# A change to a kernel

A Trainium2 kernel in Tile for eight cores. Each change is traced through the code before it is run; then its result is given, and at the end why.

## The inputs

From the reference program:

~~~python
D_MODEL = 2048
BATCH = 1
SEQ = 512
DEPTH = 1
PLE_DIM = 256
MIX_WIDTH = D_MODEL
LRU_WIDTH = MIX_WIDTH // 2
LRU_BLOCKS = 16
LRU_BLOCK_DIM = LRU_WIDTH // LRU_BLOCKS
CONV_WIDTH = 4
LRU_C = 8.0
HEAD_DIM = 64
N_HEADS = (MIX_WIDTH - LRU_WIDTH) // HEAD_DIM
N_KV = 4
HEADS_PER_KV = N_HEADS // N_KV
KV_W = N_KV * HEAD_DIM
CMP_LEN = 32
CMP_STRIDE = 16
CMP_HIDDEN = 256
SEL_BLOCK = 64
N_SELECT = 16
N_LOCAL_FORCED = 2
WINDOW = 512
Q_BLOCK = 128
SEL_Q_CHUNK = 32
N_BUCKETS = 32
MAX_DISTANCE = 128
D_FF = 4 * D_MODEL
NORM_EPS = 1e-6
NEG_INF = -1e30
FORCE_SCORE = 1e4
IN_SIZES = (LRU_WIDTH, LRU_WIDTH, N_HEADS * HEAD_DIM, KV_W, KV_W, KV_W, KV_W, KV_W, KV_W, 3 * N_HEADS)
IN_DIM = sum(IN_SIZES)
SPLIT_POINTS = tuple(int(v) for v in np.cumsum(IN_SIZES)[:-1])
kernel_name = "hymba_rglru_nsa_hybrid_layer"
~~~

The reference program's inputs, by name, type and shape, before any split over the cores:

~~~text
x: bfloat16 [1, 512, 2048]
p: bfloat16 [1, 1, 512, 256]
norm_mix_pre: bfloat16 [1, 2048]
norm_mix_post: bfloat16 [1, 2048]
norm_mlp_pre: bfloat16 [1, 2048]
norm_mlp_post: bfloat16 [1, 2048]
w_in: bfloat16 [1, 2048, 4656]
conv_w: bfloat16 [1, 4, 1024]
conv_b: bfloat16 [1, 1024]
lru_wa: bfloat16 [1, 16, 64, 64]
lru_ba: bfloat16 [1, 16, 64]
lru_wx: bfloat16 [1, 16, 64, 64]
lru_bx: bfloat16 [1, 16, 64]
lru_lambda: bfloat16 [1, 1024]
cmp_pe_k: bfloat16 [1, 32, 64]
cmp_w1_k: bfloat16 [1, 2048, 256]
cmp_w2_k: bfloat16 [1, 256, 64]
cmp_pe_v: bfloat16 [1, 32, 64]
cmp_w1_v: bfloat16 [1, 2048, 256]
cmp_w2_v: bfloat16 [1, 256, 64]
rel_bias: bfloat16 [32, 16]
gnorm_lru: bfloat16 [1, 1024]
gnorm_nsa: bfloat16 [1, 1024]
w_out: bfloat16 [1, 2048, 2048]
mlp_w1: bfloat16 [1, 2048, 8192]
mlp_w2: bfloat16 [1, 8192, 2048]
ple_gate: bfloat16 [1, 2048, 2048]
ple_proj: bfloat16 [1, 256, 2048]
~~~

## The kernel

This version passes the check below. Parts that the changes do not touch are left out, as marked.

~~~python
import math
import numpy as np
import ml_dtypes
import concourse.bass as bass
import concourse.tile as tile
from concourse.libnrt import PhysicalAddress, get_dma_mask_from_physical, logical_to_physical_core_id
from concourse import mybir
BF = mybir.dt.bfloat16
I32 = mybir.dt.int32
ET = mybir.EngineType
F32 = mybir.dt.float32
ALU = mybir.AluOpType
AF = mybir.ActivationFunctionType
AX = mybir.AxisListType
S = 512
D = 2048
KT = 16
NB = 32
EPS = 1e-6
NEG = -1e30
GC = 0.7978845608028654
RADIX = 16
NREV = 992
# ... lines 24 to 45 left out
def _bucket(n):
    if n < 16:
        return n
    v = 16 + int(math.log(n / 16.0) / math.log(8.0) * 16)
    return min(v, 31)
def _onehot_col(dist):
    col = np.zeros(33, np.float32)
    if dist < 0:
        col[32] = 1.0
        return col
    b = _bucket(dist)
    col[b] += 1.0
    col[31] -= 1.0
    return col
# ... lines 60 to 76 left out
def kernel(tc, ins, outs):
    nc = tc.nc
    V, A, G, T_, SP = nc.vector, nc.scalar, nc.gpsimd, nc.tensor, nc.sync
# ... lines 80 to 88 left out
    NV = 383 + NREV
    vec_d = nc.dram_tensor("vec_scratch", [2, NV], BF)
    from contextlib import ExitStack
    es = ExitStack()
    with es:
        def pool(name, bufs=1):
            return es.enter_context(tc.sbuf_pool(name=name, bufs=bufs))
        cst = pool("cst")
        R1, R2, R3, R4, R5, R6 = (pool(f"R{i}") for i in range(1, 7))
        wk = pool("wk")
        rot = pool("rot", 2)
        psA = es.enter_context(tc.psum_pool(name="psA", bufs=2))
        psS = es.enter_context(tc.psum_pool(name="psS", bufs=4))
        psO = es.enter_context(tc.psum_pool(name="psO", bufs=2))
        es.enter_context(tc.manual_schedule(engines={ET.PE, ET.Activation, ET.DVE, ET.Pool, ET.SP}))
        def mm(shape, name="mm"):
            return psA.tile(shape, F32, tag="mm", name=name)
        def after(dma, ins):
            tc.add_manual_dep(dma.ins, ins.ins.name,
                              mybir.DependencyInfo(mybir.DependencyClass.Sync, mybir.DependencyReason.DATA),
                              reason="load order")
        xst = [R1.tile([128, 4, 512], BF, offset=4096 * i, name=f"xst{i}") for i in range(4)]
        xT = [R1.tile([128, 4, S], BF, offset=16384 + 4096 * i, name=f"xT{i}") for i in range(4)]
        wu = [R2.tile([128, 8, 128], BF, offset=2048 * i, name=f"wu{i}") for i in range(2)]
        wgz = [R2.tile([128, 8, 128], BF, offset=4096 + 2048 * i, name=f"wgz{i}") for i in range(2)]
        cols = [("a", 256, 128), ("q", 384, 128), ("v", 640, 70)]
        wz = {}
        for nm, o, w in cols:
            wz[nm] = R2.tile([128, KT, w], BF, offset=o * KT * 2, name="wz_" + nm)
        cw1 = R2.tile([128, 32, 256], BF, offset=24832, name="cw1")
        oh = R3.tile([33, NV], BF, offset=0, name="oh")
        vrow = R3.tile([2, NV], BF, offset=2752, name="vrow")
        pst = cst.tile([128, 4, 256], BF, name="pst")
        wout = R6.tile([128, KT, 256], BF, offset=0, name="wout")
        wproj = cst.tile([128, 2, 256], BF, name="wproj")
        yl = R5.tile([128, 8, S], BF, offset=0, name="yl")
        yn = [R5.tile([128, 8, 256], BF, offset=8192 + 4096 * i, name=f"yn{i}") for i in range(2)]
        perm = cst.tile([128, 3, 128], BF, name="perm")
        ident, jrev, pswap = perm[:, 0, :], perm[:, 1, :], perm[:, 2, :]
        cf = cst.tile([128, 2], F32, name="cf")
        ones_f = cst.tile([128, 128], BF, name="ones_f")
        ones_b = cst.tile([128, 1], BF, name="ones_b")
        vst = cst.tile([32, 128], BF, name="vst")
        tab = cst.tile([33, 2], BF, name="tab")
        wab = cst.tile([128, 2, 128], BF, name="wab")
        qz = wk.tile([128, 4, S], BF, name="qz")
        vst0 = cst.tile([16, 128], BF, name="vst0")
        vst1 = cst.tile([3, 128], BF, name="vst1")
        hn = cst.tile([128, 4], F32, name="hn")
        vtok = wk.tile([128, 2, 4, 65], BF, name="vtok")
        V.memset(vtok[:], 1.0)
        vcs = wk.tile([32, 65], BF, name="vcs")
# ... lines 141 to 146 left out
        up = wk.tile([128, S + 3], F32, name="up")
        V.memset(up[:, 0:3], 0.0)
        kcT = wk.tile([128, 31], BF, name="kcT")
        V.memset(kcT[:], 0.0)
        sel = cst.tile([128, 2, 32], BF, name="sel")
        kS = wk.tile([128, S], BF, name="kS")
        kW = wk.tile([128, S], BF, name="kW")
# ... lines 154 to 156 left out
        def ld(out_, in_, us, dep=None):
            d = SP.dma_start(out=out_, in_=in_)
            tot = 0.0
            for prev, u in reversed(inflight):
                if tot >= 2.5:
                    after(d, prev)
                    break
                tot += u
            inflight.append((d, us))
            if dep is not None:
                after(d, dep)
            return d
        def ldw(nm, dst0, col, w):
            ld(wz[nm][:, :, dst0:dst0 + w], win[:, :, bass.ds(col, w)], 2.9 if w == 128 else 1.4)
        wabst = cst.tile([128, 2, 64], BF, name="wabst")
        pest = cst.tile([32, 128], BF, name="pest")
# ... lines 173 to 183 left out
        G.dma_start(out=vst[4:5, :], in_=ins["conv_b"][:, :])
        G.dma_start(out=vst[7:8, :], in_=ins["lru_lambda"][:, :])
        G.dma_start(out=vst[5:6, :], in_=ins["lru_ba"][0].rearrange("(o a) b -> o (a b)", o=1))
        G.dma_start(out=vst[6:7, :], in_=ins["lru_bx"][0].rearrange("(o a) b -> o (a b)", o=1))
        for j, nm in enumerate(("lru_wa", "lru_wx")):
            G.dma_start(out=wabst[:, j, :], in_=ins[nm][0].rearrange("b i j -> (b i) j"))
        G.dma_start(out=vst[8:9, :], in_=ins["gnorm_lru"][:, :])
        G.dma_start(out=pest[:, 0:64], in_=ins["cmp_pe_v"][0])
        G.dma_start(out=pest[:, 64:128], in_=ins["cmp_pe_k"][0])
        G.dma_start(out=vst1[0:1, :], in_=ins["gnorm_nsa"][:, :])
        G.dma_start(out=vst1[1:3, :], in_=ins["norm_mlp_pre"][0].rearrange("(a b) -> a b", b=128))
        G.dma_start(out=cf[:], in_=f_d[:, :])
        G.memset(qz[:], 0.0)
        G.memset(kS[64:128], 0.0)
        G.memset(kW[0:64], 0.0)
# ... lines 199 to 201 left out
        c16 = cst.tile([128, 1], F32, name="c16")
        G.memset(c16[:], 0.0625)
        G.tensor_copy(sel[:], ident[:, 0:2].unsqueeze(2).to_broadcast([128, 2, 32]))
        ldw("a", 0, grp * 64 + 3584 - par * 256, 64)
        ldw("a", 64, grp * 64 + 3072 + par * 1024, 64)
# ... lines 207 to 215 left out
        cw2 = cst.tile([128, 2, 2, 64], BF, name="cw2")
# ... lines 217 to 219 left out
        def dram_ap(off, dims):
            return bass.AP(tensor=base.tensor, offset=off, ap=dims)
        bz = cst.tile([128, 2, 256], BF, name="bz")
        bc = cst.tile([128, 2, 56], BF, name="bc")
        gpre = cst.tile([128, 16], F32, name="gpre")
        pt = psS.tile([128, 8, 128], BF, tag="s", name="tpv")
        T_.transpose(pt[:, 0, 0:16], vst0[:, :], ident[0:16, 0:16])
        V.tensor_copy(gpre[:], pt[:, 0, 0:16])
        def bias_rows():
            o = 0
            while o < NV:
                n = min(512, NV - o)
                pv = psS.tile([128, S], F32, tag="s", name="pv")
                T_.matmul(pv[0:2, 0:n], tab[:], oh[:, o:o + n], start=True, stop=True)
                A.copy(vrow[:, o:o + n], pv[0:2, 0:n])
                o += n
        ssx = cst.tile([128, 16], F32, name="ssx")
        def u_mm(c, ps, w):
            for kk in range(4):
                k = c * 4 + kk
                T_.matmul(ps[:], w[k // 8][:, k % 8, :], xT[c][:, kk, :], start=(k == 0), stop=(k == KT - 1))
        vec = cst.tile([128, 16], F32, name="vec")
        peT = cst.tile([128, 32], BF, name="peT")
        cvw, cvb = vec[:, 0:4], vec[:, 4:5]
        gl, gn, gmlp = vec[:, 8:9], vec[:, 9:10], vec[:, 10:12]
        lv = cst.tile([128, 8], F32, name="lv")
        bah, bxh, c1h, c1 = lv[:, 0:1], lv[:, 1:2], lv[:, 2:3], lv[:, 3:4]
        def small_vectors():
            pt = psS.tile([128, 8, 128], BF, tag="s", name="tpv2")
            T_.transpose(pt[:, 0, 0:32], vst[:, :], ident[0:32, 0:32])
            V.tensor_copy(vec[:, 0:9], pt[:, 0, 0:9])
            V.tensor_scalar(out=lv[:, 4:5], in0=vec[:, 7:8], scalar1=-1.0, scalar2=None, op0=ALU.mult)
            V.tensor_scalar(out=lv[:, 0:2], in0=vec[:, 5:7], scalar1=0.5, scalar2=None, op0=ALU.mult)
            V.tensor_tensor(out=lv[:, 5:6], in0=lv[:, 4:5], in1=vec[:, 7:8], op=ALU.min)
            for j in range(2):
                for b in range(2):
                    V.tensor_copy(wab[b * 64:(b + 1) * 64, j, b * 64:(b + 1) * 64], wabst[b * 64:(b + 1) * 64, j, :])
        def rstd(dst, src, n, nm):
            sh = list(src.shape)
            v = rot.tile(sh, F32, tag="nv", name=nm + "_v")
            V.tensor_scalar(out=v[:], in0=src, scalar1=1.0 / n, scalar2=EPS, op0=ALU.mult, op1=ALU.add)
            G.tensor_tensor(out=dst, in0=v[:], in1=hn[:, 0:sh[1]], op=ALU.pow)
        def x_stats(c):
            for t in range(4):
                junk = rot.tile([128, 512], BF, tag="junk2", name="junk")
                acc = ssx[:, t * 4 + c:t * 4 + c + 1]
                if t == 3 and c < 3:
                    V.scalar_tensor_tensor(out=junk[:], in0=xst[c][:, t, :], scalar=1.0, in1=xst[c][:, t, :],
                                           op0=ALU.mult, op1=ALU.mult, accum_out=acc)
                else:
                    A.activation(junk[:], xst[c][:, t, :], AF.Square, accum_out=acc)
        def x_trans(c):
            for kk in range(4):
                k = c * 4 + kk
                pt = psS.tile([128, 8, 128], BF, tag="s", name="tpx")
                for t in range(4):
                    T_.transpose(pt[:, t, :], xst[c][:, t, kk * 128:(kk + 1) * 128], ident)
                V.tensor_scalar(out=xT[c][:, kk, :], in0=pt[:, 0:4].rearrange("p a b -> p (a b)"),
                                scalar1=gpre[:, k:k + 1], scalar2=None, op0=ALU.mult)
        s4 = cst.tile([128, 4], F32, name="s4")
        rx = cst.tile([128, 4], F32, name="rx")
        dg = wk.tile([128, 2, 4, 128], BF, name="dg")
        rxp = wk.tile([128, 4], BF, name="rxp")
        rxd = wk.tile([128, 2, 4], F32, name="rxd")
        Rx = cst.tile([128, S], F32, name="Rx")
        wflat = vtok[:].rearrange("p a b c -> p (a b c)")
        def zmm(nm, name, spare=False, ps=None, ks=range(KT)):
            if ps is None:
                ps = psS.tile([128, S], F32, tag="s", name=name) if spare else mm([128, S], name)
            for k in ks:
                T_.matmul(ps[:], wz[nm][:, k, :], xT[k // 4][:, k % 4, :], start=(k == 0), stop=(k == KT - 1))
            return ps
        groups = [list(range(8))]
        def gather(cc, sem, dst, src, pat):
            inc = cc.remote_dma_broadcast_einops(dst, src, remote_sem=sem, repeat=pat)
            cc.wait_inc(sem, inc, acquire=[dst])
        P3 = "R p f -> S p R f"
        def phys(arm, r):
            lc = arm.logical - arm.logical % 8 + r
            return PhysicalAddress.from_phys(logical_to_physical_core_id(lc, arm.node_id_4) % 128, node_id=arm.node_id_4)
        def route(a, b):
            return get_dma_mask_from_physical(a.phys, b.phys)
        def swap(c, sem, buf):
            for arm in tc.SwitchCoreId([ET.Pool], n=256):
                r = arm.logical % 8
                me, peer = phys(arm, r), phys(arm, r ^ 1)
                c.remote_dma(buf[:, r % 2], buf[:, r % 2], remote_sem=sem, pid=peer.pnc, routing_id=peer.rid,
                             dma_engine_mask=route(me, peer))
                c.wait_inc(sem, bin(route(peer, me)).count("1"), acquire=[buf[:]])
        pg = mm([128, S], "pg")
        for _ in range(5):
            T_.matmul(pg[:], wflat[:, 0:128], wflat[:, 0:S], start=True, stop=True)
        x_trans(0); x_stats(0)
        pu = mm([128, S], "pu")
        u_mm(0, pu, wu)
        for _ in range(2):
            T_.matmul(pg[:], wflat[:, 0:128], wflat[:, 0:S], start=True, stop=True)
        x_trans(1); x_stats(1)
        u_mm(1, pu, wu)
# ... lines 319 to 324 left out
        small_vectors()
        A.activation(lv[:, 6:7], lv[:, 5:6], AF.Exp)
        A.activation(lv[:, 7:8], lv[:, 6:7], AF.Ln, bias=1.0)
        bias_rows()
        G.dma_start(out=vec_d[:, :], in_=vrow[:])
        V.tensor_copy(rxp[:], rx[:])
        V.tensor_copy(rxd[:, 0], rxp[:])
        V.tensor_tensor(out=rxd[:, 1], in0=rx[:], in1=rxd[:, 0], op=ALU.subtract)
        for t in range(4):
            for r in range(2):
                V.tensor_scalar(out=dg[:, r, t, :], in0=ident, scalar1=rxd[:, r, t:t + 1], scalar2=None, op0=ALU.mult)
        za = zmm("a", "za", True, ks=range(11))
        pr = psS.tile([128, S], F32, tag="s", name="pr")
        for r in range(2):
            T_.matmul(pr[:], ones_f[:], dg[:, r].rearrange("p a b -> p (a b)"), start=(r == 0), stop=(r == 1))
        A.copy(Rx[:], pr[:])
        zmm("a", "za", ps=za, ks=range(11, KT))
        zs = R4.tile([128, 2, S], BF, offset=0, name="zs")
        vx = wk.tile([128, 2, 4, 64], BF, name="vx")
        kv = es.enter_context(ExitStack())
        ca = kv.enter_context(tc.collective(replica_groups=groups, sems=2, shared_outs=[zs[:], vx[:]], stream="kv"))
        V.tensor_tensor(out=zs[:, bass.ds(vpar, 1), :].rearrange("p a t -> p (a t)"), in0=za[:], in1=Rx[:], op=ALU.mult)
        swap(ca, ca.sems[0], zs)
        u_mm(2, pu, wu); u_mm(3, pu, wu)
        u_mm(2, pg, wgz); u_mm(3, pg, wgz)
        A.dma_start(out=bz[:], in_=dram_ap(0, [[1, 128], [NV, 2], [1, 256]]))
        for a in range(8):
            A.dma_start(out=bc[a * 16:(a + 1) * 16, :, 0:55], in_=dram_ap(383 + a, [[62, 16], [NV, 2], [1, 55]]))
        pt = psS.tile([128, 8, 128], BF, tag="s", name="tpv3")
        T_.transpose(pt[:, 0, 0:32], pest[:, :], ident[0:32, 0:32])
        T_.transpose(pt[:, 1, 0:3], vst1[:, :], ident[0:3, 0:3])
        V.tensor_tensor(out=up[:, 3:], in0=pu[:], in1=Rx[:], op=ALU.mult)
        xc = R1.tile([128, S], F32, offset=2048, name="xc")
        V.tensor_scalar(out=xc[:], in0=up[:, 3:], scalar1=cvw[:, 3:4], scalar2=cvb, op0=ALU.mult, op1=ALU.add)
        V.scalar_tensor_tensor(out=lv[:, 5:6], in0=lv[:, 4:5], scalar=0.0, in1=lv[:, 7:8], op0=ALU.max, op1=ALU.add)
        for j in range(3):
            V.scalar_tensor_tensor(out=xc[:], in0=up[:, j:j + S], scalar=cvw[:, j:j + 1], in1=xc[:],
                                   op0=ALU.mult, op1=ALU.add)
        xcb = wk.tile([128, S], BF, name="xcb")
        V.tensor_copy(xcb[:], xc[:])
        pq = zmm("q", "pq", True, ks=range(6))
        p_r = psS.tile([128, S], F32, tag="s", name="p_r")
        T_.matmul(p_r[:], wab[:, 0, :], xcb[:], start=True, stop=True)
        p_i = psS.tile([128, S], F32, tag="s", name="p_i")
        T_.matmul(p_i[:], wab[:, 1, :], xcb[:], start=True, stop=True)
        zmm("q", "pq", ps=pq, ks=range(6, KT))
        V.tensor_scalar(out=lv[:, 2:3], in0=lv[:, 5:6], scalar1=-4.0, scalar2=None, op0=ALU.mult)
        V.tensor_scalar(out=lv[:, 3:4], in0=lv[:, 5:6], scalar1=-8.0, scalar2=None, op0=ALU.mult)
        V.tensor_copy(peT[:], pt[:, 0, 0:32])
        V.tensor_copy(vec[:, 9:12], pt[:, 1, 0:3])
        gz = R1.tile([128, S], F32, offset=4096, name="gz")
        V.tensor_tensor(out=gz[:], in0=pg[:], in1=Rx[:], op=ALU.mult)
        tcb = wk.tile([128, S], BF, name="tcb")
        lo, hi = slice(0, 64), slice(64, 128)
        def pick(dst, ps_, odd):
            V.tensor_copy(dst[ps_, :], zs[ps_, odd, :])
        pick(tcb, lo, 1); pick(tcb, hi, 0)
        blk = wk.tile([128, 32, 31], BF, name="blk")
        tview = bass.AP(tensor=tcb[:].tensor, offset=tcb[:].offset, ap=[list(tcb[:].ap[0]), [1, 32], [16, 31]])
        V.tensor_tensor(out=blk[:], in0=tview, in1=peT[:].unsqueeze(2).to_broadcast([128, 32, 31]), op=ALU.add)
        tr = R1.tile([128, S], F32, offset=6144, name="tr")
        A.activation(tr[:], p_r[:], AF.Tanh, scale=0.5, bias=bah)
        ti = R1.tile([128, S], F32, offset=8192, name="ti")
        A.activation(ti[:], p_i[:], AF.Tanh, scale=0.5, bias=bxh)
        g2 = R1.tile([128, S], F32, offset=10240, name="g2")
        A.activation(g2[:], gz[:], AF.Square)
        la = R1.tile([128, S], F32, offset=12288, name="la")
        A.activation(la[:], tr[:], AF.Exp, scale=c1h, bias=c1h)
        A.activation(tr[:], tr[:], AF.Exp, scale=c1, bias=c1)
        qsb = wk.tile([128, S], BF, name="qsb")
        V.scalar_tensor_tensor(out=qsb[:], in0=pq[:], scalar=0.125, in1=Rx[:], op0=ALU.mult, op1=ALU.mult)
        pick(kS, lo, 0); pick(kW, hi, 1)
        V.tensor_copy(qz[0:64, 2, :], qsb[0:64, :])
        V.tensor_copy(qz[64:128, 1, :], qsb[64:128, :])
        V.tensor_scalar(out=tr[:], in0=tr[:], scalar1=1.0 - 2.0 ** -24, scalar2=-1.0, op0=ALU.min, op1=ALU.mult)
        V.scalar_tensor_tensor(out=ti[:], in0=ti[:], scalar=1.0, in1=xc[:], op0=ALU.add, op1=ALU.mult)
        sg = wk.tile([128, 4, 6], F32, name="sg")
        rxh = wk.tile([128, 4], F32, name="rxh")
        V.tensor_scalar(out=rxh[:], in0=rx[:], scalar1=0.5, scalar2=None, op0=ALU.mult)
        pvs = {}
        def v_mm(t):
            pv = psS.tile([128, S], F32, tag="s", name="pvt")
            pvs[t] = pv
            for k in range(KT):
                T_.matmul(pv[:, 0:70], xT[k // 4][:, k % 4, t * 128:(t + 1) * 128], wz["v"][:, k, :],
                          start=(k == 0), stop=(k == KT - 1))
        def v_ev(t):
            pv = pvs[t]
            V.tensor_scalar(out=vx[:, bass.ds(vpar, 1), t, :].rearrange("p a d -> p (a d)"), in0=pv[:, 0:64],
                            scalar1=rx[:, t:t + 1], scalar2=None, op0=ALU.mult)
            V.tensor_scalar(out=sg[:, t, :], in0=pv[:, 64:70], scalar1=rxh[:, t:t + 1], scalar2=None, op0=ALU.mult)
        hcb = wk.tile([128, 2, 2, 31], BF, name="hcb")
        phk = mm([128, 2, 31], "phk")
        phv = mm([128, 2, 31], "phv")
        def cmp_hidden():
            for m in range(2):
                for l in range(32):
                    T_.matmul(phk[:, m, :], cw1[64:128, l, m * 128:(m + 1) * 128], blk[64:128, l, :],
                              start=(l == 0), stop=(l == 31))
                    T_.matmul(phv[:, m, :], cw1[0:64, l, m * 128:(m + 1) * 128], blk[0:64, l, :],
                              start=(l == 0), stop=(l == 31))
        pqs = psS.tile([128, S], F32, tag="s", name="pqs")
        T_.matmul(pqs[:], pswap, qsb[:], start=True, stop=True)
        A.copy(qz[0:64, 3, :], pqs[0:64, :])
        A.copy(qz[64:128, 0, :], pqs[64:128, :])
        cmp_hidden()
        V.tensor_scalar(out=g2[:], in0=g2[:], scalar1=0.044715, scalar2=1.0, op0=ALU.mult, op1=ALU.add)
        V.tensor_tensor(out=g2[:], in0=g2[:], in1=gz[:], op=ALU.mult)
        A.activation(g2[:], g2[:], AF.Tanh, scale=GC)
        A.activation(tr[:], tr[:], AF.Sqrt, scale=0.0625, bias=c16[:])
        G.tensor_tensor(out=ti[:], in0=ti[:], in1=tr[:], op=ALU.mult)
        for t in range(4):
            v_mm(t)
        for t in range(4):
            v_ev(t)
        swap(ca, ca.sems[1], vx)
        kv.close()
        A.activation(sg[:], sg[:], AF.Tanh)
        V.scalar_tensor_tensor(out=gz[:], in0=g2[:], scalar=1.0, in1=gz[:], op0=ALU.add, op1=ALU.mult)
        ylo = wk.tile([128, S], BF, name="ylo")
        hg = [R4.tile([128, 8, 2, 256], BF, offset=8192 * i, name=f"hg{i}") for i in range(2)]
        cc1 = es.enter_context(ExitStack())
        ssl = cst.tile([128, 8, 4], F32, name="ssl")
        ssn = [cst.tile([128, 8, 2], F32, name=f"ssn{i}") for i in range(2)]
        sso = [cst.tile([128, 8, 2], F32, name=f"sso{i}") for i in range(2)]
        ssh = [cst.tile([128, 8, 2], F32, name=f"ssh{i}") for i in range(2)]
        cc = cc1.enter_context(tc.collective(
            replica_groups=groups, sems=10,
            shared_outs=[t[:] for t in [yl, ssl, *yn, *ssn, *sso, *hg]]))
        semi = iter(cc.sems)
        ylg = wk.tile([128, S], BF, name="ylg")
        nmx = [R1.tile([128, 128], BF, offset=29696 + 256 * t, name=f"nmx{t}") for t in range(4)]
        mTc = [R1.tile([128, 256], BF, offset=30720 + 512 * i, name=f"mTc{i}") for i in range(2)]
        for m_ in (*nmx, *mTc):
            G.memset(m_[:], 0.0)
        V.tensor_tensor_scan(tr[:], la[:], ti[:], 0.0, ALU.mult, ALU.add)
        G.tensor_tensor(out=ylo[:], in0=tr[:], in1=gz[:], op=ALU.mult)
        G.tensor_tensor(out=ylg[:], in0=ylo[:], in1=gl.to_broadcast([128, S]), op=ALU.mult)
        gather(cc, next(semi), yl[:], ylg[:], P3)
        ysq = wk.tile([128, S], BF, name="ysq")
        wo_v = ins["w_out"][0].rearrange("(k p) c -> p k c", p=128)
        ld(pst[:], ins["p"][0, 0].rearrange("(t p) c -> p t c", p=128), 0.8)
        ld(wproj[:], ins["ple_proj"][0].rearrange("(k p) c -> p k c", p=128), 0.4)
        ld(wout[:, 0:8], wo_v[:, 0:8], 1.6)
        ld(wout[:, 8:16], wo_v[:, 8:16], 1.6)
        xo = cst.tile([128, 4, 256], BF, name="xo")
        ld(xo[:], xv[:, :, bass.ds(pid * 256, 256)], 0.8)
        gp = cst.tile([128, 2, 256], BF, name="gp")
        for j, nm in enumerate(("norm_mix_post", "norm_mlp_post")):
            ld(gp[:, j], ins[nm][0:1, :].to_broadcast([128, 256]), 0.2)
        w1v = ins["mlp_w1"][0].rearrange("(k p) c -> p k c", p=128)
        w1c = [R3.tile([128, KT, 256], BF, offset=8192 * i, name=f"w1c{i}") for i in range(4)]
        def ld_w1(i, dep=None):
            for hh in range(2):
                ld(w1c[i][:, 8 * hh:8 * hh + 8], w1v[:, 8 * hh:8 * hh + 8, i * 256:(i + 1) * 256], 1.6, dep)
        ld_w1(0)
        ld_w1(1)
        def ld_w2(lo, hi, dep):
            for i in range(lo, hi):
                if i < 8:
                    ld(w2[i][:], w2v[:, 8 * i:8 * i + 8], 1.6, dep)
                else:
                    ld(wg[:, 8 * (i - 8):8 * (i - 7)], wgv[:, 8 * (i - 8):8 * (i - 7)], 1.6, dep)
        w2 = [R2.tile([128, 8, 256], BF, offset=4096 * i, name=f"w2_{i}") for i in range(8)]
        wg = R2.tile([128, KT, 256], BF, offset=32768, name="wg")
        w2v = ins["mlp_w2"][0].rearrange("(k p) c -> p k c", p=128)
        wgv = ins["ple_gate"][0].rearrange("(k p) c -> p k c", p=128)
        h1 = wk.tile([128, 2, 2, 31], F32, name="h1")
        h2_ = wk.tile([128, 2, 2, 31], F32, name="h2c")
        def cmp_act():
            V.tensor_copy(h1[:, 0], phk[:])
            V.tensor_copy(h1[:, 1], phv[:])
            V.tensor_tensor(out=h2_[:], in0=h1[:], in1=h1[:], op=ALU.mult)
            V.tensor_scalar(out=h2_[:], in0=h2_[:], scalar1=0.044715, scalar2=1.0, op0=ALU.mult, op1=ALU.add)
            V.tensor_tensor(out=h2_[:], in0=h2_[:], in1=h1[:], op=ALU.mult)
            A.activation(h2_[:], h2_[:], AF.Tanh, scale=GC)
        def cmp_fin():
            pkc = mm([128, 2, 64], "pkc")
            for m in range(2):
                T_.matmul(pkc[0:64, 0, 0:31], cw2[:, 0, m, :], hcb[:, 0, m, :], start=(m == 0), stop=(m == 1))
            for m in range(2):
                T_.matmul(pkc[0:31, 1, :], hcb[:, 1, m, :], cw2[:, 1, m, :], start=(m == 0), stop=(m == 1))
            V.tensor_scalar(out=kcT[0:64, :], in0=pkc[0:64, 0, 0:31], scalar1=0.5, scalar2=None, op0=ALU.mult)
            V.tensor_scalar(out=vcs[0:31, 0:64], in0=pkc[0:31, 1, :], scalar1=0.5, scalar2=None, op0=ALU.mult)
        def lru_sq():
            psq = psS.tile([128, S], F32, tag="s", name="psq")
            for t in range(4):
                T_.matmul(psq[:, t:t + 1], ysq[:, t * 128:(t + 1) * 128], ones_b[:], start=True, stop=True)
            sslo = cst.tile([128, 4], F32, name="sslo")
            V.tensor_copy(sslo[:], psq[:, 0:4])
            gather(cc, next(semi), ssl[:], sslo[:], P3)
        pTa = [[R1.tile([128, 384], BF, offset=16384 + 768 * j, name=f"pTa0_{j}") for j in range(4)],
               [R1.tile([128, 896], BF, offset=20480 + 1792 * j, name=f"pTa1_{j}") for j in range(4)]]
        pTc = [R1.tile([32, 2, 256], BF, offset=27648 + 1024 * i, name=f"pTc{i}") for i in range(2)]
        nmc = [cst.tile([128, 4], BF, name=f"nmc{i}") for i in range(2)]
        po = {}
        PJ = (1, 3, 0, 2)
        def qs(j, lo, hi):
            return qz[:, PJ.index(j), lo * 128:hi * 128]
        def keys(j):
            return (kS, kW)[j % 2]
        def scores(t, gs=None, later=None):
            n = (t + 1) * 128
            per = (4, 2, 1, 1)[t]
            for g0 in (range(0, 4, per) if gs is None else gs):
                ps = psS.tile([128, per, 512 // per], F32, tag="s", name="ps")
                for g in range(per):
                    j = PJ[g0 + g]
                    T_.matmul(ps[:, g, 0:n], qs(j, t, t + 1), keys(j)[:, 0:n], start=True, stop=False)
                    w = min(n, 256)
                    T_.matmul(ps[:, g, n - w:n], jrev, bz[:, j // 2, 256 - w:256], start=False, stop=True)
                def red(g0=g0, ps=ps):
                    V.tensor_reduce(nmx[t][:].rearrange("p (g c) -> p g c", c=32)[:, g0:g0 + per, 0], ps[:, :, 0:n], axis=AX.X, op=ALU.max, negate=True)
                if later is None:
                    red()
                else:
                    later.append(red)
        def max_rows(half):
            pt = psS.tile([128, 8, 128], BF, tag="s", name="tpm")
            for i in range(2):
                T_.transpose(pt[:, i, :], nmx[half * 2 + i][:], ident)
            for p in (2, 0, 3, 1):
                r = slice(32 * p, 32 * p + 1)
                V.tensor_copy(qz[r, p, half * 256:half * 256 + 256], pt[r, 0:2, :].rearrange("p a b -> p (a b)"))
        def probs(half, j):
            h = j // 2
            dst = pTa[half][j]
            lo = half * 2
            for b0 in range(0, lo + 2, 2):
                ps = psS.tile([128, S], F32, tag="s", name="pst")
                o = 0
                for b in (b0, b0 + 1):
                    f = max(b, lo)
                    w = (lo + 2 - f) * 128
                    bq = [q for q in range(f, lo + 2) if q - b in (0, 1)]
                    T_.matmul(ps[:, o:o + w], keys(j)[:, b * 128:(b + 1) * 128], qs(j, f, lo + 2), start=True, stop=not bq)
                    for q in bq:
                        d = 128 if q == b else 0
# ... lines 563 to 566 left out
        def pv(half, j):
            h, a = j // 2, j % 2
            for i in range(2):
                t = half * 2 + i
                if t not in po:
                    po[t] = psO.tile([128, 6, 65], F32, tag="o", name="po")
# ... lines 573 to 579 left out
        def cmp_scores(half, later=None):
            ps = psS.tile([128, 4, 128], F32, tag="s", name="psc")
# ... lines 582 to 587 left out
            def red():
                V.tensor_reduce(nmc[half][:], ps[:, :, 0:31], axis=AX.X, op=ALU.max, negate=True)
# ... lines 590 to 593 left out
        def cmp_rows(half):
            pt = psS.tile([128, 8, 128], BF, tag="s", name="tpmc")
            for i in range(2):
                T_.transpose(pt[0:2, i, :], nmc[half][:, 2 * i:2 * i + 2], ident)
            V.tensor_copy(mTc[half][0:2], pt[0:2, 0:2, :].rearrange("p a b -> p (a b)"))
        def cmp_probs(half):
            lo = half * 2
            ps = psS.tile([128, 2, 256], F32, tag="s", name="pstc")
            for h in range(2):
                T_.matmul(ps[0:31, h, :], kcT[:], qs(2 * h, lo, lo + 2), start=True, stop=False)
                for i in range(2):
                    c0 = 8 * (3 - lo - i)
                    T_.matmul(ps[0:31, h, i * 128:(i + 1) * 128], bc[:, h, c0:c0 + 31], jrev, start=False, stop=False)
                T_.matmul(ps[0:31, h, :], sel[:, h, 0:31], mTc[half][:], start=False, stop=True)
            A.activation(pTc[half][0:31], ps[0:31], AF.Exp)
        def cmp_pv(half):
            for i in range(2):
                t = half * 2 + i
                for h in range(2):
                    T_.matmul(po[t][:, h * 3, :], pTc[half][0:31, h, i * 128:(i + 1) * 128], vcs[0:31, :], start=True, stop=True)
        pT = R1.tile([128, 2, S], BF, offset=14336, name="pT")
        ppj = cst.tile([128, 4, 256], BF, name="ppj")
        def p_proj():
            for k in range(2):
                pt = psA.tile([128, 8, 128], BF, tag="mm", name="tpp")
                for t in range(4):
                    T_.transpose(pt[:, t, :], pst[:, t, k * 128:(k + 1) * 128], ident)
                A.copy(pT[:, k, :], pt[:, 0:4].rearrange("p a b -> p (a b)"))
            yield
            for t in range(4):
                pp = psS.tile([128, 256], F32, tag="s", name="pp")
                for k in range(2):
                    T_.matmul(pp[:], pT[:, k, t * 128:(t + 1) * 128], wproj[:, k, :], start=(k == 0), stop=(k == 1))
                A.activation(ppj[:, t, :], pp[:], AF.Copy, scale=0.5)
                yield
        ssno = [cst.tile([128, 2], F32, name=f"ssno{i}") for i in range(2)]
        ssoo = [cst.tile([128, 2], F32, name=f"ssoo{i}") for i in range(2)]
        ssho = [cst.tile([128, 2], F32, name=f"ssho{i}") for i in range(2)]
        ynT = [cst.tile([128, 256], BF, name=f"ynT{i}") for i in range(2)]
        ytbs, yts = {}, {}
        last = {}
        def norm(half):
            ts = (half * 2, half * 2 + 1)
            cf6 = rot.tile([128, 2, 6], F32, tag="cf6", name="cf6")
            yt = R1.tile([128, 2, 128], F32, offset=2048 + 1024 * half, name="yt")
            yw = R1.tile([128, 2, 6, 64], F32, offset=4096 + 3072 * half, name="yw")
            ytb = rot.tile([128, 2, 128], BF, tag="ytb", name="ytb")
            ytbs[half] = ytb
            yts[half] = yt
            for i, t in enumerate(ts):
                V.reciprocal(cf6[:, i, :], po[t][:, :, 64])
            V.tensor_tensor(out=cf6[:], in0=cf6[:], in1=sg[:, ts[0]:ts[0] + 2, :], op=ALU.mult)
            for i, t in enumerate(ts):
                V.tensor_tensor(out=yw[:, i], in0=po[t][:, :, 0:64], in1=cf6[:, i].unsqueeze(2).to_broadcast([128, 6, 64]), op=ALU.mult)
            w3 = yw[:].rearrange("p i (h a) d -> p (i h) a d", a=3)
            yv = yt[:].rearrange("p i (h d) -> p (i h) d", h=2)
            V.tensor_tensor(out=yv, in0=w3[:, :, 0], in1=w3[:, :, 1], op=ALU.add)
            V.tensor_tensor(out=ytb[:].rearrange("p i (h d) -> p (i h) d", h=2), in0=yv, in1=w3[:, :, 2], op=ALU.add)
        def send_yn(half):
            ptn = psS.tile([128, 8, 128], BF, tag="s", name="tpn")
            for i in range(2):
                T_.transpose(ptn[:, i, :], ytbs[half][:, i], ident)
            last["yn", half] = V.tensor_scalar(out=ynT[half][:], in0=ptn[:, 0:2].rearrange("p a b -> p (a b)"), scalar1=gn, scalar2=None, op0=ALU.mult)
            gather(cc, next(semi), yn[half][:], ynT[half][:], P3)
            for i in range(2):
                A.activation(yts[half][:, i], ytbs[half][:, i], AF.Square, accum_out=ssno[half][:, i:i + 1])
            gather(cc, next(semi), ssn[half][:], ssno[half][:], P3)
        rl = cst.tile([128, 4], F32, name="rl")
        sl4 = cst.tile([128, 4], F32, name="sl4")
        hres = cst.tile([128, 4, 256], F32, name="hres")
        def outproj(half):
            o = rot.tile([128, 2, 256], F32, tag="o", name="o")
            pls = []
            for i in range(2):
# ... lines 668 to 670 left out
                for k in range(8):
                    T_.matmul(pl[:, 0, :], yl[:, k, t * 128:(t + 1) * 128], wout[:, k, :], start=(k == 0), stop=(k == 7))
            yield
            for i in range(2):
                t = half * 2 + i
                A.activation(o[:, i, :], pls[i][:, 0, :], AF.Copy, scale=rl[:, t:t + 1])
            yield
            rn = rot.tile([128, 2], F32, tag="rn", name="rn")
            sn2 = rot.tile([128, 2], F32, tag="sn2", name="sn2")
            V.reduce_sum(sn2[:], ssn[half][:].rearrange("p r t -> p t r"), axis=AX.X)
            rstd(rn[:], sn2[:], 1024, f"rn{half}")
            for i in range(2):
                pn = mm([128, 2, 256], "pn")
                for k in range(8):
                    T_.matmul(pn[:, 0, :], yn[half][:, k, i * 128:(i + 1) * 128], wout[:, 8 + k, :], start=(k == 0), stop=(k == 7))
                V.scalar_tensor_tensor(out=o[:, i, :], in0=pn[:, 0, :], scalar=rn[:, i:i + 1], in1=o[:, i, :], op0=ALU.mult, op1=ALU.add)
                junk = rot.tile([128, 256], BF, tag="junk2", name="junk2")
                A.activation(junk[:], o[:, i, :], AF.Square, accum_out=ssoo[half][:, i:i + 1])
                if i == 0:
                    yield
            gather(cc, next(semi), sso[half][:], ssoo[half][:], P3)
            yield
            so2 = rot.tile([128, 2], F32, tag="so2", name="so2")
            ro = rot.tile([128, 2], F32, tag="ro", name="ro")
            V.reduce_sum(so2[:], sso[half][:].rearrange("p r t -> p t r"), axis=AX.X)
            rstd(ro[:], so2[:], D, f"ro{half}")
            hgT = cst.tile([128, 2, 256], BF, name=f"hgT{half}")
# ... lines 698 to 701 left out
            for i in range(2):
                hb = rot.tile([128, 256], BF, tag="hb", name="hb")
                V.tensor_tensor(out=hb[:], in0=o[:, i, :], in1=xo[:, half * 2 + i, :], op=ALU.add)
                hbs.append(hb)
            yield
            pt = psS.tile([128, 2, 2, 128], BF, tag="s", name="tph")
# ... lines 708 to 710 left out
            for m in range(2):
                last[half] = V.tensor_scalar(out=hgT[:, m, :], in0=pt[:, m].rearrange("p a b -> p (a b)"), scalar1=gmlp[:, m:m + 1], scalar2=None, op0=ALU.mult)
            gather(cc, next(semi), hg[half][:].rearrange("p r m t -> p r (m t)"), hgT[:].rearrange("p m t -> p (m t)"), P3)
            yield
            for i in range(2):
                t = half * 2 + i
                V.tensor_tensor(out=hres[:, t, :], in0=o[:, i, :], in1=xo[:, t, :], op=ALU.add)
                junk = rot.tile([128, 256], BF, tag="junk2", name="junk2")
                A.activation(junk[:], hres[:, t, :], AF.Square, accum_out=ssho[half][:, i:i + 1])
            yield
        def adv(g, n=1):
            for _ in range(n):
                next(g, None)
        pj = p_proj()
        cmp_act()
        scores(0)
        V.tensor_copy(vtok[:, :, :, 0:64], vx[:])
        V.scalar_tensor_tensor(out=hcb[:], in0=h2_[:], scalar=1.0, in1=h1[:], op0=ALU.add, op1=ALU.mult)
        scores(1)
        cmp_fin()
        A.activation(ysq[:], ylo[:], AF.Square)
        red0 = []
        scores(2, (0,), red0)
        max_rows(0)
        adv(pj)
        cmp_scores(0)
# ... lines 737 to 739 left out
        probs(0, 1); pv(0, 0)
        V.tensor_scalar(out=sg[:], in0=sg[:], scalar1=0.5, scalar2=0.5, op0=ALU.mult, op1=ALU.add)
        V.tensor_scalar(out=sg[:, 0, :].rearrange("p (r a) -> p r a", r=2)[:, :, 0],
                        in0=sg[:, 0, :].rearrange("p (r a) -> p r a", r=2)[:, :, 0],
                        scalar1=cf[:, 0:1], scalar2=None, op0=ALU.mult)
        red0[0]()
        probs(0, 2); pv(0, 1); cmp_probs(0)
        scores(2, (1,))
        probs(0, 3); pv(0, 2); cmp_pv(0)
        scores(2, (2,))
        pv(0, 3)
        red2 = []
        scores(2, (3,), red2)
        cmp_scores(1, red2)
        scores(3, (0,), red2)
        norm(0)
        op0, op1 = outproj(0), outproj(1)
        adv(op0)
        V.reduce_sum(sl4[:], ssl[:].rearrange("p r t -> p t r"), axis=AX.X)
        rstd(rl[:], sl4[:], 1024, "rl")
        send_yn(0)
        adv(op0)
        ld_w1(2, last["yn", 0])
        for r in red2:
            r()
        scores(3, (1, 2, 3))
        adv(op0)
        max_rows(1); cmp_rows(1)
# ... lines 768 to 779 left out
        adv(op0)
        ld_w1(3, last["yn", 1])
        ld_w2(0, 3, last["yn", 1])
        hid = [[R1.tile([128, 8, 2, 256], BF, offset=8192 * i, name=f"hid0_{i}") for i in range(4)], []]
        ho = [R5.tile([128, 4, 512], BF, offset=4096 * i, name=f"ho{i}") for i in range(2)]
        phs = {}
        def up_mm(half, mp, ms=(0, 1)):
            if 0 in ms:
                phs[half, mp] = mm([128, 2, 256], "ph")
            ph = phs[half, mp]
            for m in ms:
                for k in range(KT):
                    T_.matmul(ph[:, m, :], w1c[mp][:, k, m * 128:(m + 1) * 128], hg[half][:, k // 2, k % 2, :],
                              start=(k == 0), stop=(k == KT - 1))
        def up_ev(half, mp):
            rl_ = rot.tile([128, 512], BF, tag="relu", name="rl_")
            A.activation(rl_[:], phs[half, mp][:].rearrange("p a b -> p (a b)"), AF.Relu)
            last["up", half, mp] = V.tensor_tensor(out=ho[half][:, mp], in0=rl_[:], in1=rl_[:], op=ALU.mult)
        def mlp_up(half, mp):
            up_mm(half, mp)
            up_ev(half, mp)
        def send_hid(c2, sem, half, mp):
            gather(c2, sem, hid[half][mp][:].rearrange("p r m t -> p r (m t)"), ho[half][:, mp], P3)
        mlp_up(0, 0)
        ld_w2(3, 10, last["up", 0, 0])
# ... lines 805 to 812 left out
        up_ev(0, 2)
        cc1.close()
        with tc.collective(replica_groups=groups, sems=6, shared_outs=[t[:] for t in [*hid[0], *ssh]], stream="hid0") as c2:
            for mp in range(3):
                send_hid(c2, c2.sems[mp], 0, mp)
            adv(op1)
            mlp_up(0, 3)
            send_hid(c2, c2.sems[3], 0, 3)
            for h in range(2):
                gather(c2, c2.sems[4 + h], ssh[h][:], ssho[h][:], P3)
        for mp in range(4):
            mlp_up(1, mp)
            hid[1].append(R3.tile([128, 8, 2, 256], BF, offset=8192 * mp, name=f"hid1_{mp}"))
        with tc.collective(replica_groups=groups, sems=4, shared_outs=[t[:] for t in hid[1]], stream="hid1") as c2:
            for mp in range(4):
                send_hid(c2, c2.sems[mp], 1, mp)
        h2g = [R4.tile([128, 8, 2, 128], BF, offset=4096 * i, name=f"h2g{i}") for i in range(4)]
        ssf = [cst.tile([128, 8, 1], F32, name=f"ssf{i}") for i in range(4)]
        ssfo = [cst.tile([128, 1], F32, name=f"ssfo{i}") for i in range(4)]
        outr = [(R5 if t < 2 else R6).tile([128, 8, 256], BF, offset=(8192 if t < 2 else 0) + 4096 * (t % 2), name=f"outr{t}")
                for t in range(4)]
        c3 = es.enter_context(tc.collective(replica_groups=groups, sems=12,
                                            shared_outs=[t[:] for t in [*h2g, *ssf, *outr]], stream="post"))
        sem3 = iter(c3.sems)
        h2 = hres
        rh = cst.tile([128, 4], F32, name="rh")
        fs = {}
        def rh_calc(half):
            sh2 = rot.tile([128, 2], F32, tag="sh2", name="sh2")
            V.reduce_sum(sh2[:], ssh[half][:].rearrange("p r t -> p t r"), axis=AX.X)
            V.tensor_scalar(out=sh2[:], in0=sh2[:], scalar1=1.0 / D, scalar2=EPS, op0=ALU.mult, op1=ALU.add)
            V.reciprocal(rh[:, 2 * half:2 * half + 2], sh2[:])
        def down(t):
# ... lines 846 to 852 left out
            f = rot.tile([128, 256], F32, tag="f", name="f")
            fs[t] = f
            A.activation(f[:], pf[:], AF.Copy, scale=rh[:, t:t + 1])
            junk = rot.tile([128, 256], BF, tag="junk2", name="junk2")
# ... lines 857 to 860 left out
        def post_a(t):
            f = fs[t]
            sf = rot.tile([128, 1], F32, tag="sf", name="sf")
            rf = rot.tile([128, 1], F32, tag="rf", name="rf")
            V.reduce_sum(sf[:], ssf[t][:].rearrange("p r t -> p (r t)"), axis=AX.X)
            rstd(rf[:], sf[:], D, f"rf{t}")
            if t == 3:
                V.tensor_tensor(out=obs[0][:], in0=obs[0][:], in1=ppj[:, 0, :], op=ALU.mult)
            V.scalar_tensor_tensor(out=f[:], in0=f[:], scalar=rf[:], in1=gp[:, 1, :], op0=ALU.mult, op1=ALU.mult)
            hb = rot.tile([128, 256], BF, tag="hb", name="hb2")
            V.tensor_tensor(out=hb[:], in0=f[:], in1=hres[:, t, :], op=ALU.add)
            hbp[t] = hb
        def post_b(t):
            f, hb = fs[t], hbp[t]
            h2T = rot.tile([128, 2, 128], BF, tag="h2T", name="h2T")
            pt = psS.tile([128, 8, 128], BF, tag="s", name="tph2")
            for m in range(2):
                T_.transpose(pt[:, m, :], hb[:, m * 128:(m + 1) * 128], ident)
            V.tensor_copy(h2T[:], pt[:, 0:2, :])
            gather(c3, next(sem3), h2g[t][:].rearrange("p r m t -> p r (m t)"), h2T[:].rearrange("p m t -> p (m t)"), P3)
            if t < 3:
                res(t)
        def res(t):
            V.tensor_tensor(out=h2[:, t, :], in0=fs[t][:], in1=hres[:, t, :], op=ALU.add)
            V.tensor_tensor(out=h2[:, t, :], in0=h2[:, t, :], in1=ppj[:, t, :], op=ALU.add)
        def ple_a(t):
            pgt = psS.tile([128, 256], F32, tag="s", name="pgt")
            for k in range(KT):
                T_.matmul(pgt[:], h2g[t][:, k // 2, k % 2, :], wg[:, k, :], start=(k == 0), stop=(k == KT - 1))
            th = rot.tile([128, 256], F32, tag="th", name="th")
            obs[t] = th
            A.activation(th[:], pgt[:], AF.Tanh, scale=0.5)
        def ple_b(t):
            th = obs[t]
            if t:
                V.tensor_tensor(out=th[:], in0=th[:], in1=ppj[:, t, :], op=ALU.mult)
            ob = cst.tile([128, 256], BF, name=f"ob{t}")
            V.tensor_tensor(out=ob[:], in0=th[:], in1=h2[:, t, :], op=ALU.add)
            A.copy(outr[t][:, 0, :], ob[:])
            obf[t] = ob
# ... lines 901 to 932 left out
~~~

## The check

Each version is built for the chip and then run in the instruction-level simulator with its race detector on. The run must end, and the outputs must be finite and agree with the reference within bounds. A version can fail by a data race, a semaphore race, a deadlock, NaN or inf, wrong values, a read of memory that it has not written, or a refusal by the build. The simulator fills memory that was never written with NaN and refuses most reads of bytes that still belong to an earlier tile. Tile gives a tile its slot at its first write; tiles of one tag take their slots in the order in which the code first writes them, while other ready work may be reordered; a deadlock over slots is found when the kernel is built.

## Change 1, to the kernel above

~~~diff
--- before.py
+++ after.py
@@ -94,7 +94,7 @@
         def pool(name, bufs=1):
             return es.enter_context(tc.sbuf_pool(name=name, bufs=bufs))
         cst = pool("cst")
-        R1, R2, R3, R4, R5, R6 = (pool(f"R{i}") for i in range(1, 7))
+        R1, R2, R3, R4, R5, R6, R7 = (pool(f"R{i}") for i in range(1, 8))
         wk = pool("wk")
         rot = pool("rot", 2)
         psA = es.enter_context(tc.psum_pool(name="psA", bufs=2))
@@ -278,7 +278,7 @@
                                 scalar1=gpre[:, k:k + 1], scalar2=None, op0=ALU.mult)
         s4 = cst.tile([128, 4], F32, name="s4")
         rx = cst.tile([128, 4], F32, name="rx")
-        dg = wk.tile([128, 2, 4, 128], BF, name="dg")
+        dg = R7.tile([128, 2, 4, 128], BF, offset=0, name="dg")
         rxp = wk.tile([128, 4], BF, name="rxp")
         rxd = wk.tile([128, 2, 4], F32, name="rxd")
         Rx = cst.tile([128, S], F32, name="Rx")
@@ -309,6 +309,10 @@
         pg = mm([128, S], "pg")
         for _ in range(5):
             T_.matmul(pg[:], wflat[:, 0:128], wflat[:, 0:S], start=True, stop=True)
+        zs = R4.tile([128, 2, S], BF, offset=0, name="zs")
+        vx = wk.tile([128, 2, 4, 64], BF, name="vx")
+        kv = es.enter_context(ExitStack())
+        ca = kv.enter_context(tc.collective(replica_groups=groups, sems=2, shared_outs=[zs[:], vx[:]], stream="kv"))
         x_trans(0); x_stats(0)
         pu = mm([128, S], "pu")
         u_mm(0, pu, wu)
@@ -338,11 +342,8 @@
         for r in range(2):
             T_.matmul(pr[:], ones_f[:], dg[:, r].rearrange("p a b -> p (a b)"), start=(r == 0), stop=(r == 1))
         A.copy(Rx[:], pr[:])
+        A.activation(lv[:, 6:7], lv[:, 5:6], AF.Tanh)
         zmm("a", "za", ps=za, ks=range(11, KT))
-        zs = R4.tile([128, 2, S], BF, offset=0, name="zs")
-        vx = wk.tile([128, 2, 4, 64], BF, name="vx")
-        kv = es.enter_context(ExitStack())
-        ca = kv.enter_context(tc.collective(replica_groups=groups, sems=2, shared_outs=[zs[:], vx[:]], stream="kv"))
         V.tensor_tensor(out=zs[:, bass.ds(vpar, 1), :].rearrange("p a t -> p (a t)"), in0=za[:], in1=Rx[:], op=ALU.mult)
         swap(ca, ca.sems[0], zs)
         u_mm(2, pu, wu); u_mm(3, pu, wu)
@@ -393,10 +394,15 @@
         A.activation(tr[:], tr[:], AF.Exp, scale=c1, bias=c1)
         qsb = wk.tile([128, S], BF, name="qsb")
         V.scalar_tensor_tensor(out=qsb[:], in0=pq[:], scalar=0.125, in1=Rx[:], op0=ALU.mult, op1=ALU.mult)
+        pqs = psS.tile([128, S], F32, tag="s", name="pqs")
+        T_.matmul(pqs[:], pswap, qsb[:], start=True, stop=True)
         pick(kS, lo, 0); pick(kW, hi, 1)
         V.tensor_copy(qz[0:64, 2, :], qsb[0:64, :])
         V.tensor_copy(qz[64:128, 1, :], qsb[64:128, :])
         V.tensor_scalar(out=tr[:], in0=tr[:], scalar1=1.0 - 2.0 ** -24, scalar2=-1.0, op0=ALU.min, op1=ALU.mult)
+        A.activation(tr[:], tr[:], AF.Sqrt, scale=0.0625, bias=c16[:])
+        V.tensor_copy(qz[0:64, 3, :], pqs[0:64, :])
+        V.tensor_copy(qz[64:128, 0, :], pqs[64:128, :])
         V.scalar_tensor_tensor(out=ti[:], in0=ti[:], scalar=1.0, in1=xc[:], op0=ALU.add, op1=ALU.mult)
         sg = wk.tile([128, 4, 6], F32, name="sg")
         rxh = wk.tile([128, 4], F32, name="rxh")
@@ -423,24 +429,12 @@
                               start=(l == 0), stop=(l == 31))
                     T_.matmul(phv[:, m, :], cw1[0:64, l, m * 128:(m + 1) * 128], blk[0:64, l, :],
                               start=(l == 0), stop=(l == 31))
-        pqs = psS.tile([128, S], F32, tag="s", name="pqs")
-        T_.matmul(pqs[:], pswap, qsb[:], start=True, stop=True)
-        A.copy(qz[0:64, 3, :], pqs[0:64, :])
-        A.copy(qz[64:128, 0, :], pqs[64:128, :])
         cmp_hidden()
         V.tensor_scalar(out=g2[:], in0=g2[:], scalar1=0.044715, scalar2=1.0, op0=ALU.mult, op1=ALU.add)
         V.tensor_tensor(out=g2[:], in0=g2[:], in1=gz[:], op=ALU.mult)
         A.activation(g2[:], g2[:], AF.Tanh, scale=GC)
-        A.activation(tr[:], tr[:], AF.Sqrt, scale=0.0625, bias=c16[:])
+        V.scalar_tensor_tensor(out=gz[:], in0=g2[:], scalar=1.0, in1=gz[:], op0=ALU.add, op1=ALU.mult)
         G.tensor_tensor(out=ti[:], in0=ti[:], in1=tr[:], op=ALU.mult)
-        for t in range(4):
-            v_mm(t)
-        for t in range(4):
-            v_ev(t)
-        swap(ca, ca.sems[1], vx)
-        kv.close()
-        A.activation(sg[:], sg[:], AF.Tanh)
-        V.scalar_tensor_tensor(out=gz[:], in0=g2[:], scalar=1.0, in1=gz[:], op0=ALU.add, op1=ALU.mult)
         ylo = wk.tile([128, S], BF, name="ylo")
         hg = [R4.tile([128, 8, 2, 256], BF, offset=8192 * i, name=f"hg{i}") for i in range(2)]
         cc1 = es.enter_context(ExitStack())
@@ -448,19 +442,11 @@
         ssn = [cst.tile([128, 8, 2], F32, name=f"ssn{i}") for i in range(2)]
         sso = [cst.tile([128, 8, 2], F32, name=f"sso{i}") for i in range(2)]
         ssh = [cst.tile([128, 8, 2], F32, name=f"ssh{i}") for i in range(2)]
-        cc = cc1.enter_context(tc.collective(
-            replica_groups=groups, sems=10,
-            shared_outs=[t[:] for t in [yl, ssl, *yn, *ssn, *sso, *hg]]))
-        semi = iter(cc.sems)
         ylg = wk.tile([128, S], BF, name="ylg")
-        nmx = [R1.tile([128, 128], BF, offset=29696 + 256 * t, name=f"nmx{t}") for t in range(4)]
-        mTc = [R1.tile([128, 256], BF, offset=30720 + 512 * i, name=f"mTc{i}") for i in range(2)]
+        nmx = [R7.tile([128, 128], BF, offset=256 * t, name=f"nmx{t}") for t in range(4)]
+        mTc = [R7.tile([128, 256], BF, offset=1024 + 512 * i, name=f"mTc{i}") for i in range(2)]
         for m_ in (*nmx, *mTc):
             G.memset(m_[:], 0.0)
-        V.tensor_tensor_scan(tr[:], la[:], ti[:], 0.0, ALU.mult, ALU.add)
-        G.tensor_tensor(out=ylo[:], in0=tr[:], in1=gz[:], op=ALU.mult)
-        G.tensor_tensor(out=ylg[:], in0=ylo[:], in1=gl.to_broadcast([128, S]), op=ALU.mult)
-        gather(cc, next(semi), yl[:], ylg[:], P3)
         ysq = wk.tile([128, S], BF, name="ysq")
         wo_v = ins["w_out"][0].rearrange("(k p) c -> p k c", p=128)
         ld(pst[:], ins["p"][0, 0].rearrange("(t p) c -> p t c", p=128), 0.8)
@@ -724,10 +710,25 @@
         pj = p_proj()
         cmp_act()
         scores(0)
+        v_mm(0); v_mm(1)
+        V.scalar_tensor_tensor(out=hcb[:], in0=h2_[:], scalar=1.0, in1=h1[:], op0=ALU.add, op1=ALU.mult)
+        v_ev(0); v_ev(1)
+        cmp_fin()
+        scores(1)
+        v_mm(2); v_mm(3)
+        v_ev(2); v_ev(3)
+        swap(ca, ca.sems[1], vx)
+        kv.close()
+        A.activation(sg[:], sg[:], AF.Tanh)
+        cc = cc1.enter_context(tc.collective(
+            replica_groups=groups, sems=10,
+            shared_outs=[t[:] for t in [yl, ssl, *yn, *ssn, *sso, *hg]]))
+        semi = iter(cc.sems)
+        V.tensor_tensor_scan(tr[:], la[:], ti[:], 0.0, ALU.mult, ALU.add)
+        G.tensor_tensor(out=ylo[:], in0=tr[:], in1=gz[:], op=ALU.mult)
+        G.tensor_tensor(out=ylg[:], in0=ylo[:], in1=gl.to_broadcast([128, S]), op=ALU.mult)
+        gather(cc, next(semi), yl[:], ylg[:], P3)
         V.tensor_copy(vtok[:, :, :, 0:64], vx[:])
-        V.scalar_tensor_tensor(out=hcb[:], in0=h2_[:], scalar=1.0, in1=h1[:], op0=ALU.add, op1=ALU.mult)
-        scores(1)
-        cmp_fin()
         A.activation(ysq[:], ylo[:], AF.Square)
         red0 = []
         scores(2, (0,), red0)
~~~

### Trace

1. The hunks in order:
 - Pool `R7` is added.
 - `dg` moves from `wk` to `R7` offset 0.
 - `zs`, `vx` and collective `kv` (2 semaphores, Pool swaps) open before `x_trans(0)` instead of after `Rx`.
 - A Tanh from `lv[:, 5:6]` into `lv[:, 6:7]` is added after `A.copy(Rx[:], pr[:])`.
 - `pqs` (tag "s") and its two evacuations move earlier, and the evacuations go from A to V; the Sqrt on `tr` also moves earlier.
 - At the old place, `gz`'s final product moves before the `ti` product, and v_mm, v_ev, the second swap, `kv.close()` and the sg Tanh leave.
 - The `cc` collective and the scan/ylo/ylg/gather lines leave; `nmx` and `mTc` move from `R1` to `R7`.
 - All that left returns after `scores(0)`, interleaved with hcb, `cmp_fin` and `scores(1)`.

2. Space in R7. `dg` is 2·4·128·2 = 2048 bytes per partition. `nmx` covers 256·t, so 0 to 1024; `mTc` covers 1024 to 2048. R7 needs 2048 bytes and `wk` gives 2048 back. R1 still reaches 32768 through `xT[3]` (28672 to 32768). The sum is unchanged.

3. Does `nmx` overwrite a live `dg`? `dg` is last read by the `pr` matmuls. The memsets `G.memset(m_[:], 0.0)` are the first writes of `nmx` and `mTc`, and come far later in code. Tile puts the release of `dg`, hence the PE reads, before them. The memsets also precede every reduce into `nmx`, so the columns that `max_rows` transposes beside column 0 of each group hold zeros.

4. The added Tanh. It reads `lv[:, 5:6]`, written in `small_vectors()` by the `min`, which is finite. It overwrites `lv[:, 6:7]`, whose only printed reader is the earlier `A.activation(lv[:, 7:8], lv[:, 6:7], AF.Ln, bias=1.0)`. `lv[:, 5:6]` is rewritten later by V's `op0=ALU.max, op1=ALU.add`; that is a tracked write after read. The value in column 6 is used by no printed line, so the instruction only touches the activation table.

5. Early opening of `kv`. Entry offers `zs` and `vx` to the peer before any local work on them. Is anything else on those bytes? `zs` is R4 0 to 2048; the only other printed R4 tiles are `hg` and `h2g`, both later. `vx` has its own place in `wk`. The peer writes the half that `buf[:, r % 2]` names on its side, which is the other parity; V writes half `vpar`. These are the same pairs of accesses as with the late opening. The core's readers wait through `c.wait_inc(..., acquire=[buf[:]])`. Between entry and swap 0 the Pool queue carries only local work such as `G.dma_start(out=vec_d[:, :], in_=vrow[:])` and nothing printed that waits for a peer. Lines 319 to 324 are left out; all four `xst` chunks of 512 columns make up the full 2048, so the printed statistics call for no exchange.

6. PSUM tag "s" near `pqs`. First writes run za, pr, tpv3, pq, p_r, p_i, pqs over 4 slots. p_r follows pr, p_i follows za, pqs follows tpv3. tpv3's readers `V.tensor_copy(peT[:], ...)` and `V.tensor_copy(vec[:, 9:12], ...)` precede `qsb` on V. The pqs matmul needs `qsb`, which needs pq, complete on PE earlier. Could V block on itself? Its pqs copies stand after `qsb` and need only PE's pqs matmul, whose own waits are all earlier V work. No cycle.

7. Legality of the pqs copies. V reads fp32 PSUM and writes bf16 SBUF, `qz[0:64, 3, :]` from `pqs[0:64]` and `qz[64:128, 0, :]` from `pqs[64:128]`. The PSUM page of the Trainium skill allows VectorE reads there; the narrow write goes to SBUF, so its 4-byte PSUM write rule does not apply. `qz` was cleared by `G.memset(qz[:], 0.0)` and these are the same slices as before.

8. Sqrt earlier. On A the order is Exp la, Exp tr, Sqrt tr. Sqrt waits for V's `min`/`mult` on `tr`, which waits for the Exp. V then goes to pqs and `ti` without needing Sqrt. The next A item, Tanh on `g2`, needs V's two `g2` operations, which are reachable. Pool's `ti` product needs V's `ti` and A's `tr`, both earlier. Values are the same: the input to Sqrt is still the `tr` after `op1=ALU.mult`.

9. `gz`: V's final product needs Tanh `g2`. It has no dependence on `v_mm` or `kv`, so moving it ahead is sound; `ylo` reads it later on Pool.

10. The late `v_mm`: what now lies between that touches its operands? `xT` occupies R1 16384 to 32768. `pTa` starts at 16384 and `pTc` at 27648; their tile() calls come before `v_mm`, but slots are taken at first write. The printed `pTc` writer, the Exp in `cmp_probs`, and the calls to `probs` come after `v_mm(3)`; the body of `probs` is partly left out. The old `nmx` at 29696 would have collided with `xT[3]`, and it now lies in R7. `pT` at 14336 to 16384 is below `xT`. `wz["v"]` is R2 20480 to 22720; `w2_5` covers 20480 to 24576 but is loaded by `ld_w2(3, 10, ...)`, after the second send. `xT` and `wz["v"]` are intact.

11. Slots over the new sequence: pqs, ps(scores 0), pvt0, pvt1, ps1a, ps1b, pvt2, pvt3. ps1a takes pqs's slot (V copies done), ps1b takes ps0's (its reduce runs at once as `later` is None), pvt2 and pvt3 take the slots of pvt0 and pvt1, evacuated by `v_ev(0); v_ev(1)`. On V the order is cmp_act, reduce 0, hcb, v_ev 0 and 1, cmp_fin copies, reduces of scores(1), v_ev 2 and 3. On PE it is scores(0), v_mm 0 and 1, cmp_fin, scores(1), v_mm 2 and 3. cmp_fin on PE needs hcb, which needs A's Tanh of `h2_`, then only V's cmp_act. No wait points forward.

12. Tag "mm" has 2 slots: pg, pu, phk, phv, pkc. phk follows pu (read by `up`), phv follows pg (read by `gz`), pkc follows phk (read by `V.tensor_copy(h1[:, 0], phk[:])`). All readers come earlier. `adv(pj)` still comes after.

13. Swap 1 and closing. All four `v_ev` write `vx` before `swap(ca, ca.sems[1], vx)`, and `V.tensor_copy(vtok..., vx[:])` follows its wait. `kv.close()` then `cc` keeps the old order of closing and opening, so two semaphores are waited before release as before. `hg[0]` overlaps `zs`; its tile() call now precedes the close, but its offer to peers is made by `cc`'s entry, after the last `pick`. The collective's internals are not printed.

14. Names and order: `cc` and `semi` are first used by the moved `gather(cc, next(semi), yl...)`, after their definition. `send_yn`, `lru_sq` and `outproj` read them only when called later, and the order of `next(semi)` is unchanged with `yl` first. The sg Tanh follows all v_ev and precedes the `0.5, 0.5` scaling. The scan needs Pool's `ti`, queued before swap 1, so V cannot wait on a Pool instruction behind it; the vtok copy waits on a swap whose V inputs precede it.

15. No fault was found. The riskiest new access is the late `v_mm` reading `xT` after R1 neighbours are declared; moving `nmx`/`mTc` to `R7` with `pTa` written only from `probs(0, 1)` on closes it. The remaining doubt is the early collective entry, whose machinery is unseen. The forecast is that it passes.

Verdict before the run: it passes the check (chance of passing: 85 in 100).

### Result

The version passed the check.

## Why change 1 passed

A near version deadlocked:

~~~text
concourse.bass_interp.DeadlockException: Deadlock detected!
Tile nmx0_1225 (needed by I-1231, InstMemset from kernel.py::449) is waiting for a slot of tag 'offset=29696 bytes=256 bufs=1 align_bytes=32' of pool 'R1' (bufs=1); live tiles on the bytes of that tag's free slots: xT3_143.
If tiles on the same bytes must be live at the same time, give one of them other bytes, for example with offset= or a larger ring window.
Core 0, ins I-1232, InstMemset from kernel.py::449 deadlocked waiting for instruction I-1231, InstMemset from kernel.py::449 to start in instruction I-1232
[cut]
~~~

From that version to this one:

~~~diff
--- before.py
+++ after.py
@@ -95,5 +95,5 @@
             return es.enter_context(tc.sbuf_pool(name=name, bufs=bufs))
         cst = pool("cst")
-        R1, R2, R3, R4, R5, R6 = (pool(f"R{i}") for i in range(1, 7))
+        R1, R2, R3, R4, R5, R6, R7 = (pool(f"R{i}") for i in range(1, 8))
         wk = pool("wk")
         rot = pool("rot", 2)
@@ -279,5 +279,5 @@
         s4 = cst.tile([128, 4], F32, name="s4")
         rx = cst.tile([128, 4], F32, name="rx")
-        dg = wk.tile([128, 2, 4, 128], BF, name="dg")
+        dg = R7.tile([128, 2, 4, 128], BF, offset=0, name="dg")
         rxp = wk.tile([128, 4], BF, name="rxp")
         rxd = wk.tile([128, 2, 4], F32, name="rxd")
@@ -444,6 +444,6 @@
         ssh = [cst.tile([128, 8, 2], F32, name=f"ssh{i}") for i in range(2)]
         ylg = wk.tile([128, S], BF, name="ylg")
-        nmx = [R1.tile([128, 128], BF, offset=29696 + 256 * t, name=f"nmx{t}") for t in range(4)]
-        mTc = [R1.tile([128, 256], BF, offset=30720 + 512 * i, name=f"mTc{i}") for i in range(2)]
+        nmx = [R7.tile([128, 128], BF, offset=256 * t, name=f"nmx{t}") for t in range(4)]
+        mTc = [R7.tile([128, 256], BF, offset=1024 + 512 * i, name=f"mTc{i}") for i in range(2)]
         for m_ in (*nmx, *mTc):
             G.memset(m_[:], 0.0)
~~~

The fragile place is the `G.memset(m_[:], 0.0)` over `nmx` and `mTc`, because this change moves `v_mm` behind it. `v_mm` reads every `xT`, and `xT[3]` holds R1 bytes 28672 to 32768.

In the near version `nmx0` sits at R1 offset 29696. The message says it waits for a slot on bytes where `xT3_143` is live. From the code, a cycle follows that the message does not print in full:
- the memset waits for the last `v_mm` reads of `xT[3]` on PE;
- PE reaches `v_mm(2); v_mm(3)` only after `cmp_fin()`, which needs `hcb`;
- `hcb` stands on V behind the reduce of `scores(0)`;
- that reduce writes `nmx[0]` and waits for the memset.

Here `nmx` and `mTc` lie in R7, 0 to 2048, bytes shared only with `dg`. Its last readers, the `pr` matmuls, come long before, so the memsets need nothing that lies behind them.

In the kernel before the change the R1 offsets were safe because all four `v_mm` stood ahead of the memsets.

The deciding rule, that a tile takes its bytes only when the earlier tile on them is released, is in the message. The queue order is in the code.

On a chip. No chip run of this version is shown, and a pass in the simulator leaves that open.

The trace in hindsight. The forecast was right. Step 10 decided it: "The old `nmx` at 29696 would have collided with `xT[3]`, and it now lies in R7". Steps 2 and 3 supply the byte sums and the early release of `dg`; the sums recount correctly.

Step 11 lists V's queue order rightly, but its "then only V's cmp_act" is incomplete, as it names data needs alone: on V, `hcb` also stands behind the reduce of `scores(0)`, which waits for the memset of `nmx[0]`. That edge closes the near version's cycle, and the trace never drew the cycle.

Step 15's "`pTa` written only from `probs(0, 1)` on" rests on left-out lines: `pv(0, 0)` likely needs an earlier `probs` call. Steps 5 and 13 rest on the unprinted `vpar` and the collective's closing. The pass settles, in the simulator, the doubt over the early entry of `kv`.

To carry over. When reads of a tile are moved later past the first write of another tile on the same bytes, check whether the moved reads depend, through queue order, on a user of that new tile; if so, give the new tile other bytes or keep the reads ahead of its first write.
